# Two-layer token mixer with attention, long convolution, state-space scan and MLP

A Trainium2 kernel in Tile, and a series of changes to it. Each change is traced through the code, then its result is given.

The kernel runs two layers over 512 latent and 256 context tokens, with float32 products made from three float32r matmuls on high and low parts. `load_units` streams weight units in list order through three `raw_p` and four `wsp_p` slots, with `wx` in place of `wsp_p` for the "o" units 0 and 1. Each layer does two attention branches, stores them in `y_d`, then interleaves the generators `hyena`, `ssd` and the modulation sections in `weave`, and ends with the output projection and the MLP. PSUM and SBUF working tiles come from tagged pools pushed and popped per phase. Tile supplies the semaphores, and the order in which the code first writes the tiles of a tag fixes the order in which they get slots.

## The inputs

The reference program's inputs, by name, type and shape:

~~~text
x: float32 [1, 512, 1024]
c: float32 [1, 1024]
ctx: float32 [1, 256, 1024]
c_ctx: float32 [1024]
w_mod: float32 [2, 1024, 6144]
b_mod: float32 [2, 6144]
norm_mix_pre: float32 [2, 1024]
norm_mix_post: float32 [2, 1024]
norm_mlp_pre: float32 [2, 1024]
norm_mlp_post: float32 [2, 1024]
w_in: float32 [2, 1024, 2568]
w_out: float32 [2, 1024, 1024]
ssd_conv_w: float32 [2, 5, 512]
ssd_conv_b: float32 [2, 512]
ssd_a_log: float32 [2, 2, 4]
ssd_dt_bias: float32 [2, 2, 4]
ssd_d: float32 [2, 4]
ssd_norm: float32 [2, 256]
hy_conv_w: float32 [2, 3, 768]
hy_conv_b: float32 [2, 768]
hy_w1: float32 [2, 33, 64]
hy_b1: float32 [2, 64]
hy_freq1: float32 [2, 64]
hy_w2: float32 [2, 64, 64]
hy_b2: float32 [2, 64]
hy_freq2: float32 [2, 64]
hy_w3: float32 [2, 64, 1024]
hy_b3: float32 [2, 1024]
hy_bias: float32 [2, 2, 256]
attn_sink: float32 [2, 4]
q_norm: float32 [2, 64]
k_norm: float32 [2, 64]
mlp_w1: float32 [2, 1024, 4096]
mlp_w2: float32 [2, 4096, 1024]
~~~

## The kernel

This version passes the check below. Parts that the changes do not touch are left out, as marked.

~~~python
import itertools
import math
from contextlib import ExitStack
import numpy as np
import concourse.bass as bass
import concourse.tile as tile
from concourse import mybir
from concourse.masks import make_identity
from concourse._compat import with_exitstack
F32 = mybir.dt.float32
F32R = mybir.dt.float32r
BF16 = mybir.dt.bfloat16
I32 = mybir.dt.int32
AF = mybir.ActivationFunctionType
ALU = mybir.AluOpType
AX = mybir.AxisListType
ADD, SUB, MUL = ALU.add, ALU.subtract, ALU.mult
D = 1024
SEQ = 512
CTX = 256
NTOK = SEQ + CTX
NT = NTOK // 128
DEPTH = 2
HD = 64
EPS = 1e-6
D_FF = 4096
GRID_W = 64
ROPE_THETA = 10000.0
HY_EMB = 33
HY_BANDS = 16
HY_TARGET = 1e-2
HY_MAX_DECAY = math.log(HY_TARGET) / 0.3
HY_MIN_DECAY = math.log(HY_TARGET) / 1.5
OFF_B, OFF_C, OFF_D = 776, 1544, 2056
WU = 264
NEG = -1.0e30
P_CW, P_CB, P_HW, P_HB, P_HBIAS = 0, 20, 24, 42, 48
P_NMIX, P_NMLP, P_BM, P_SN, P_B3 = 52, 60, 68, 100, 102
P_N = 110
R_DTB, R_AL, R_DS, R_SK, R_QN, R_KN, R_N = 0, 8, 16, 20, 24, 88, 152
def hi12(v):
    v = np.ascontiguousarray(v, np.float32)
    u = v.view(np.uint32)
    u = (u + np.uint32(0x7FF) + ((u >> np.uint32(12)) & np.uint32(1))) & np.uint32(0xFFFFF000)
    return u.view(np.float32)
def hilo(v):
    h = hi12(np.asarray(v, np.float64).astype(np.float32))
    lo = hi12((np.asarray(v, np.float64) - h).astype(np.float32))
    return h, lo
def shape_constants():
    out = {}
    for n in (SEQ, CTX):
# ... lines 53 to 57 left out
        F = np.stack([np.cos(th) + sg * np.sin(th), np.cos(th) - sg * np.sin(th)])
# ... lines 59 to 94 left out
    col = np.tile(np.arange(GRID_W, dtype=f32), SEQ // GRID_W)
# ... lines 96 to 109 left out
def layout(inp):
    f = {k: np.ascontiguousarray(v) for k, v in inp.items()}
    L = DEPTH
# ... lines 113 to 121 left out
    def cols(v, n):
        return v.reshape(L, n, 128).transpose(0, 2, 1)
# ... lines 124 to 133 left out
    pp[:, :, P_B3:P_B3 + 8] = cols(f["hy_b3"], 8)
    a["pf"] = np.stack([f[nm].reshape(128) for nm in ("hy_b1", "hy_b2", "hy_freq1", "hy_freq2")], axis=1)
    a["pp"] = pp
    a["rows"] = np.concatenate([f["ssd_dt_bias"].reshape(L, 8), f["ssd_a_log"].reshape(L, 8), f["ssd_d"],
# ... lines 138 to 140 left out
MARKS = None
PRIO_W = 4000
PM = (3, 2, 1)
SF = (5, 6, 8, 8)
W0 = (3, 2)
ME = (4, 1, 2)
EN = (("dve",), ("act", "dve"), ("dve",))
W2 = (1, 1, 2, 1)
W_IN_UNITS = (("dq", [(2056, 256)]), ("dkv", [(2312, 256)]), ("cq", [(1544, 256)]), ("ckv", [(1800, 256)]),
              ("h0", [(776, 256)]), ("h1", [(1032, 256)]), ("h2", [(1288, 256)]),
              ("z", [(0, 256), (768, 8)]), ("x0", [(256, 256)]), ("x1", [(512, 256)]))
def chain(*gens):
    for g in gens:
        yield from g
def cut(x, c0, n):
    return x[0][:, c0:c0 + n] if c0 < SEQ else x[1][:, c0 - SEQ:c0 - SEQ + n]
class K:
    def __init__(self, tc, A, out, taps, ctx, nlayers=DEPTH):
        self.tc, self.nc, self.A, self.out, self.taps = tc, tc.nc, A, out, taps
        self.nl = nlayers
        P = lambda n, b, **kw: ctx.enter_context(tc.tile_pool(name=n, bufs=b, **kw))
        self.cst = P("cst", 1)
        self.lp = P("lp", 1)
        self.raw_p = P("raw", 3)
        self.wsp_p = P("wsp", 4)
        self.t2_p = P("t2", 5)
        self.sm_p = P("sm", 3)
        self.pad = self.sm_p.tile([128, 24], F32, tag="pad", name="pad", bufs=1)
        self.n = 0
        self.st = ""
        self.lab = "setup"
        self.slots = {}
    def weave(self, *gens):
        live = [[g, n, self.st, self.lab] for g, n in gens]
        while live:
            for e in list(live):
                self.st = e[2]
                self.mark(e[3])
                for _ in range(e[1]):
                    if next(e[0], self) is self:
                        live.remove(e)
                        break
                e[2], e[3] = self.st, self.lab
    def do(self, *gens):
        for g in gens:
            for _ in g:
                pass
    def mark(self, label):
        self.lab = label
        if MARKS is not None:
            MARKS.append((label, int(self.nc.get_next_instruction_name().split("-")[-1])))
    def nm(self, s):
        self.n += 1
        return f"{s}_{self.n}"
    def push(self, name, tags, side="left", psum=False):
        kw = dict(space=bass.MemoryType.PSUM) if psum else dict(side=side)
        pool = self.tc.alloc_tile_pool(name=self.nm(name), bufs=1, reuse_waits="tile", **kw)
        for tag, v in tags.items():
            assert tag not in self.slots, tag
            self.slots[tag] = (pool,) + v
        return pool, list(tags)
    def pop(self, h):
        h[0].release()
        for t in h[1]:
            del self.slots[t]
    def a(self, tag, shape=None, dt=None):
        pool, w, d, b = self.slots[tag]
        shape = [128] + list((shape,) if isinstance(shape, int) else shape or (w,))
        assert int(np.prod(shape[1:])) <= w, (tag, shape)
        return pool.tile(shape, dt or d, tag=tag, name=self.nm(tag), bufs=b)
    def t2(self, shape=(128, 512), dt=F32):
        return self.t2_p.tile(list(shape), dt, tag="t", name=self.nm("t"))
    def sm(self, n, dt=F32, tag="s", bufs=None):
        if n > 8:
            bufs = {"s": 4, "ry": 2}.get(tag, 1)
        return self.sm_p.tile([128, n], dt, tag=f"{self.st}{tag}{n}", name=self.nm("s"), bufs=bufs)
    def pg(self):
        return self.a("pg")
    def hi(self, dst, src, eng="act"):
        if eng == "act":
            self.nc.scalar.activation(dst, src, AF.Copy)
        else:
            self.nc.vector.tensor_copy(dst, src)
    def lo(self, dst, src, h):
        self.nc.vector.tensor_tensor(dst, src, h.bitcast(F32), SUB)
    def rsqrt(self, ms, n, w=0):
# ... lines 227 to 242 left out
    def rms_r(self, ss, n, width):
        ms = self.sm(n, F32, "ms", 4)
        self.nc.vector.tensor_scalar(ms, ss, 1.0 / width, EPS, MUL, ADD)
        return self.rsqrt(ms, n)
    def mm3(self, out, ah, al, bh, bl, first, last):
        mm = self.nc.tensor.matmul
        mm(out, ah, bh, start=first, stop=False)
        mm(out, ah, bl, start=False, stop=False)
        mm(out, al, bh, start=False, stop=last)
    def tap(self, name, ap, where=None):
        if name in self.taps:
            o = self.taps[name]
            self.nc.sync.dma_start(o if where is None else o[where], ap)
    def plan(self):
        A, U = self.A, []
        for l in range(self.nl):
# ... lines 259 to 264 left out
            for ab, f, q in self.mlp_order():
# ... lines 266 to 268 left out
                else:
                    U.append(((l, "b", f, q), [[A["mlp_w2"][l][r + 256 * hf:r + 256 * hf + 256, 512 * q:512 * q + 512]]
                                               for hf in range(2)]))
        self.units = U
        self.upos = {k: i for i, (k, _) in enumerate(U)}
        self.utiles = {}
        self.unext = 0
    def mlp_order(self):
        o = [("a", 0, 0), ("a", 0, 1)]
        for f in range(1, 8):
            o += [("a", f, 0), ("b", f - 1, 0), ("b", f - 1, 1), ("a", f, 1)]
        return o + [("b", 7, 0), ("b", 7, 1)]
    def load_units(self, upto, prio=PRIO_W):
        nc = self.nc
        with self.tc.high_priority(offset=prio):
            while self.unext <= min(upto, len(self.units) - 1):
                key, halves = self.units[self.unext]
                hs = []
                for pcs in halves:
                    nk = pcs[0].shape[0] // 128
                    wd = 512 if nk == 2 else 256 if len(pcs) == 1 else WU
                    raw = self.raw_p.tile([128, nk, wd], F32, tag="r", name=self.nm("r"))
                    if key[1] == "o" and key[2] < 2:
                        sp = self.a("wx", (2, nk, wd))
                    else:
                        sp = self.wsp_p.tile([128, 2, nk, wd], F32R, tag="w", name=self.nm("w"))
                    n = 0
                    for ap in pcs:
                        w = ap.shape[1]
                        nc.sync.dma_start(raw[:, :, n:n + w], ap.rearrange("(k p) n -> p k n", p=128))
                        n += w
                    self.hi(sp[:, 0, :, :n], raw[:, :, :n])
                    self.lo(sp[:, 1, :, :n], raw[:, :, :n], sp[:, 0, :, :n])
                    hs.append(sp)
                self.utiles[key] = hs
                self.unext += 1
    def unit(self, *key, ahead=1):
        self.load_units(self.upos[key] + ahead)
        hs = self.utiles[key]
        def w(part, k, c0, n):
            return hs[k // 4][:, part, k % 4, c0:c0 + n]
        return w
    def tform(self, w, c0, XT, block, m=128):
        p = self.pg()
        mm = self.nc.tensor.matmul
        b0, bn = block
        for k in range(8):
            Xh, Xl = cut(XT[0][k], b0, bn), cut(XT[1][k], b0, bn)
            self.mm3(p[:m, :bn], w(0, k, c0, m), w(1, k, c0, m), Xh, Xl, k == 0, k == 7)
        return p
    def nform(self, w, c0, n, XT, t, out):
        for k in range(8):
            xh, xl = cut(XT[0][k], 128 * t, 128), cut(XT[1][k], 128 * t, 128)
            self.mm3(out, xh, xl, w(0, k, c0, n), w(1, k, c0, n), k == 0, k == 7)
    def nform2(self, ws, X, t, out):
        ts = slice(128 * t, 128 * t + 128)
        for k in range(4):
            w = ws[k // 2][:, :, k % 2]
            self.mm3(out, X[k][0][:, ts], X[k][1][:, ts], w[:, 0], w[:, 1], k == 0, k == 3)
    def setup(self):
        nc, A = self.nc, self.A
        self.ident = self.cst.tile([128, 128], F32, name="ident")
        make_identity(nc, self.ident)
        self.identr = self.cst.tile([128, 128], F32R, name="identr")
        nc.vector.tensor_copy(self.identr, self.ident)
        self.cT = self.cst.tile([128, 8, 2], F32, name="cT")
# ... lines 335 to 340 left out
        self.one = self.cst.tile([128, 1], F32, name="one")
        nc.gpsimd.memset(self.one, 1.0)
        self.scT = self.cst.tile([128, 8, 2], F32, name="scT")
        nc.vector.scalar_tensor_tensor(self.scT.rearrange("p k c -> p (k c)"), th, 1.0, ch, ADD, MUL)
        self.jn = self.cst.tile([128, 1024], BF16, name="jn")
        self.pp = []
        for l in range(self.nl):
            t = self.cst.tile([128, P_N], F32, name=f"pp{l}")
            nc.sync.dma_start(t, A["pp"][l])
            self.pp.append(t)
        self.tri = self.cst.tile([128, 5, 128], F32, name="tri")
        self.rope = self.cst.tile([128, 2, 4, 64], F32, name="rope")
        self.wmask = self.cst.tile([128, 384], F32R, name="wmask")
        self.rows = self.cst.tile([128, DEPTH, R_N], F32, name="rows")
        self.xd = self.tc.dram_tile([NTOK, D], F32, name="xd")
        self.us_d = [self.tc.dram_tile([6, 128, NTOK], F32, name=f"us{l}") for l in range(self.nl)]
        self.xb_d = [self.tc.dram_tile([4, 128, NTOK], F32, name=f"xb{l}") for l in range(self.nl)]
        self.sz_d = [self.tc.dram_tile([NTOK, 256], F32, name=f"sz{l}") for l in range(self.nl)]
        self.y_d = [self.tc.dram_tile([4, 128, NTOK], F32, name=f"yy{l}") for l in range(self.nl)]
        self.spec = {(l, n): self.tc.dram_tile([n // 128, 128, 1024], F32, name=f"spec{l}_{n}")
                     for l in range(self.nl) for n in ((SEQ, CTX) if l < DEPTH - 1 else (SEQ,))}
        self.mods = {}
        self.gates = {}
    def setup2(self):
        nc, A = self.nc, self.A
        nc.sync.dma_start(self.tri.rearrange("p a b -> p (a b)"), A["tri"])
        nc.sync.dma_start(self.rope.rearrange("p a b c -> p (a b c)"), A["rope"])
        nc.gpsimd.dma_start(self.wmask, A["wmask"])
        for l in range(self.nl):
            nc.sync.dma_start(self.rows[:, l, :], A["rows"][l:l + 1].to_broadcast([128, R_N]))
    def mod_section(self, l, s):
        self.mark("mod_section")
        nc = self.nc
        self.st = "m"
        p = self.a("pmod" if "pmod" in self.slots else "pn" if "pn" in self.slots else "pg")
        for k in range(8):
            raw = self.a("wm") if "wm" in self.slots else self.raw_p.tile([128, 1024], F32, tag="r", name=self.nm("r"))
            nc.sync.dma_start(raw, self.A["w_mod"][l, 128 * k:128 * k + 128, 1024 * s:1024 * s + 1024])
            for q in range(4):
                nc.tensor.matmul(p[32 * q:32 * q + 2, 0:256], self.scT[:, k, :],
                                 raw[:, 256 * q:256 * q + 256], start=k == 0, stop=k == 7)
            yield
# ... lines 383 to 390 left out
    def mod_sums(self, l, s, hf):
        nc = self.nc
        acc = self.a("x", (2, 512))
        for kp in range(4):
            self.mark("mod_section")
            raw = self.raw_p.tile([128, 2, 512], F32, tag="r", name=self.nm("r"))
# ... lines 397 to 408 left out
    def mod_rows(self, acc):
        nc = self.nc
        p = self.a("pn")
        for r in range(4):
            nc.tensor.matmul(p[32 * r:32 * r + 1, 0:256], self.one, acc[:, r // 2, 256 * (r % 2):256 * (r % 2) + 256],
                             start=True, stop=True)
        ms = [self.t2() for _ in range(2)]
        for r in range(4):
            nc.scalar.activation(ms[r // 2][0:1, 256 * (r % 2):256 * (r % 2) + 256], p[32 * r:32 * r + 1, 0:256], AF.Copy)
        return ms
    def mod_cols(self, l, s, idx, gain=None):
# ... lines 420 to 435 left out
        o = self.lp.tile([128, 8, 2], F32, tag=f"mod{idx}", name=self.nm("mod"), bufs=2)
# ... lines 437 to 444 left out
    def mod_gate_rows(self, l, s, post, hf, ms, d):
        nc = self.nc
        c = 512 * hf
        for src in (self.A["b_mod"][l:l + 1, 1024 * s + c:1024 * s + c + 512], self.A[post][l:l + 1, c:c + 512]):
            rr = self.t2()
            nc.sync.dma_start(rr[0:2], src.to_broadcast([2, 512]))
            for m, pr, _ in ms:
                nc.vector.tensor_tensor(m[pr], m[pr], rr[pr], ADD if src.name == self.A["b_mod"].name else MUL)
        for m, pr, rows in ms:
            nc.gpsimd.dma_start(d[rows if isinstance(rows, slice) else slice(rows, rows + 1), c:c + 512], m[pr])
# ... lines 455 to 468 left out
    def mod_list(self, l):
        return [self.mod_gate(l, 2, "norm_mix_post"), self.mod_cols(l, 3, 2), self.mod_cols(l, 4, 3, P_NMLP),
                self.mod_gate(l, 5, "norm_mlp_post")]
    def mod_first(self, l):
        return [self.mod_cols(l, 0, 0), self.mod_cols(l, 1, 1, P_NMIX)]
    def gate(self, l, s, which):
        t = self.a("gt")
        self.nc.sync.dma_start(t, self.gates[l, s][which:which + 1].to_broadcast([128, 1024]))
        return t
    def pre_norm(self, xs, xrs):
        nc = self.nc
        self.st = "r"
        ss = self.sm(len(xs))
        for i, x in enumerate(xs):
            nc.scalar.activation(self.jn if xrs[i] is x else xrs[i], x, AF.Square, accum_out=ss[:, i:i + 1])
        r = self.rms_r(ss, len(xs), D)
        for i, x in enumerate(xs):
            nc.scalar.activation(xrs[i], x, AF.Copy, scale=r[:, i:i + 1])
    def new_xt(self, halves=(0, 1), need=True):
        return [[(self.a(f"xl{h}"), self.a(f"xc{h}") if need else None) for h in halves for _ in range(4)] for _ in range(2)]
    def push_xt(self, halves=(0, 1), need=True):
        tags = {}
        for h in halves:
            tags[f"xl{h}"] = (SEQ, F32R, 8)
            if need:
                tags[f"xc{h}"] = (CTX, F32R, 8)
        return self.push("xt", tags)
    def pre_pair(self, xr2, pair, XT, a, sh, eng):
        nc = self.nc
        w = 0 if pair < 2 else 1
# ... lines 499 to 531 left out
    def filter_head(self):
# ... lines 533 to 538 left out
        for i in range(2):
            dst = self.a("fh")
            for n, o in seqs:
# ... lines 542 to 544 left out
                MAGIC = 12582912.0
# ... lines 546 to 551 left out
    def filter_tables(self, n):
        big = n == SEQ
        ts = []
        for i in range(4 if big else 1):
            t = self.a("ft")
            self.nc.gpsimd.dma_start(t, self.A["ker%d" % n][i])
            ts.append(t.rearrange("p (a b k) -> p a b k", a=2, b=2) if big else
                      t.rearrange("p (a b c k) -> p a b c k", a=2, b=2, c=2))
        return ts
    def filter_seq(self, l, n, tabs, v=""):
# ... lines 562 to 570 left out
        for o in range(2):
# ... lines 572 to 595 left out
            for cs in range(2):
                X = [self.a("fx" + v, (nb, 256)) for _ in range(2)]
# ... lines 598 to 631 left out
    def conv(self, acc, ps, n, w, b, taps):
        nc = self.nc
        r = taps // 2
        u = self.t2()
        nc.scalar.activation(u[:, :n], ps[:, :n], AF.Copy)
        nc.scalar.activation(acc[:, :n], ps[:, :n], AF.Identity, scale=w[:, r:r + 1], bias=b)
        for j in range(taps):
            s = j - r
            if s == 0:
                continue
            t0, t1 = max(0, -s), n - max(0, s)
            nc.vector.scalar_tensor_tensor(acc[:, t0:t1], u[:, t0 + s:t1 + s], w[:, j:j + 1], acc[:, t0:t1], MUL, ADD)
# ... lines 644 to 657 left out
    def hyena(self, l, n, off, YT):
# ... lines 659 to 665 left out
        def tmp(shape):
            return self.a("hf", shape) if big else self.t2((128,) + shape)
        def bank(tag):
            return self.a(tag if big else "pc")
# ... lines 670 to 672 left out
        for o in range(2):
            ft = {}
            def ftab(sg, tcx, hl, kc):
                i = kc if big else 0
                if i not in ft:
                    ft[i] = self.a("ht")
                    nc.gpsimd.dma_start(ft[i], A["fwd%d" % n][i])
                if big:
                    c0 = 512 * sg + 256 * tcx + 128 * hl
                else:
                    c0 = 512 * sg + 256 * hl + 128 * kc
                return ft[i][:, c0:c0 + 128]
# ... lines 685 to 691 left out
            X = []
            for sg in range(2 if big else 1):
# ... lines 694 to 702 left out
                yield
            def xs(sg, tcx, hl):
                c0 = 256 * (tcx if big else sg)
                return X[sg if big else 0][:, hl, c0:c0 + 256]
            uv = []
            for kc in range(nk):
# ... lines 709 to 722 left out
                af = a.rearrange("p s c -> p (s c)")
                self.hi(u[:, 0], af)
                self.lo(u[:, 1], af, u[:, 0])
                uv.append(u)
                yield
            if big:
                ps = [bank("ph3") for _ in range(2)]
            else:
                p = bank("pc")
                ps = [p[:, 0:n], p[:, n:2 * n]]
            for kc in range(nk):
                tb = self.a("ht")
                nc.gpsimd.dma_start(tb, A["inv%d" % n][kc])
                tb = tb.rearrange("p (a b t) -> p a b t", a=2, b=2)
                for c in range(2):
                    for sg in range(2):
                        cc = 256 * sg + 128 * c
                        po = ps[c][:, 256 * sg:256 * sg + 256] if big else ps[c]
                        self.mm3(po, uv[kc][:, 0, cc:cc + 128], uv[kc][:, 1, cc:cc + 128], tb[:, sg, 0, :], tb[:, sg, 1, :],
                                 kc == 0 and sg == 0 and (big or c == 0), kc == nk - 1 and sg == 1 and (big or c == 1))
                yield
            for c in range(2):
                gate = tmp((n,))
                nc.sync.dma_start(gate, self.us_d[l][2 + 2 * o + c][:, off:off + n])
                yv = tmp((n,))
                p = ps[c]
                if big:
                    dd = tmp((256,))
                    nc.scalar.activation(dd, p[:, 256:512], AF.Copy)
                    nc.vector.tensor_tensor(yv[:, 0:h], p[:, 0:256], dd, ADD)
                    nc.vector.tensor_tensor(yv[:, n - 1:h - 1:-1], p[:, 0:256], dd, SUB)
                    src = yv
                else:
# ... lines 756 to 759 left out
                    nc.vector.tensor_tensor(z[c], yv, gate, MUL)
                else:
                    nc.vector.tensor_tensor(yv, yv, gate, MUL)
                    yh = cut(YT[0][2 + c], off, n)
                    self.hi(yh, yv, "dve")
                    self.lo(cut(YT[1][2 + c], off, n), yv, yh)
                yield
    def ssd_in(self, l, XT):
        self.mark("ssd_in")
        nc = self.nc
        self.st = "g"
        need = l < DEPTH - 1
        lat, cx = (0, SEQ), (SEQ, CTX)
        pp = self.pp[l]
        w = self.unit(l, "z")
        dtr = self.lp.tile([128, NT, 8], F32, tag="dtr", name=self.nm("dtr"))
        for t in range(NT):
            p = self.pg()
            if t < 4 or need:
                self.nform(w, 0, 264, XT, t, p[:, :264])
                th, s = self.t2((128, 256)), self.t2((128, 256))
                nc.scalar.activation(th, p[:, 0:256], AF.Tanh, scale=0.5)
                nc.vector.scalar_tensor_tensor(s, th, 1.0, p[:, 0:256], ADD, MUL)
                nc.gpsimd.dma_start(self.sz_d[l][128 * t:128 * t + 128], s)
                nc.scalar.activation(dtr[:, t, :], p[:, 256:264], AF.Copy)
            else:
                if t == 4:
                    pd = self.tform(w, 256, XT, cx, 8)
                    dtT = self.t2((128, CTX))[:8]
                    nc.scalar.activation(dtT, pd[:8, :CTX], AF.Copy)
                nc.tensor.transpose(p[:, 0:8], dtT[:, 128 * (t - 4):128 * (t - 3)], self.ident[:8, :8])
                nc.scalar.activation(dtr[:, t, :], p[:, 0:8], AF.Copy)
        self.ssd_pre(l, dtr)
        self.mark("ssd_in")
        self.st = "g"
        wh = self.sm(24)
        nc.vector.tensor_scalar(wh, pp[:, P_CW:P_CW + 24], 0.5, None, MUL)
        for q in range(2):
            w = self.unit(l, f"x{q}")
            for c in range(2):
                m = 2 * q + c
                blocks = [lat, cx] if (need or m < 3) else [lat]
                for o0, nn in blocks:
                    p = self.tform(w, 128 * c, XT, (o0, nn))
                    acc, th = self.t2()[:, :nn], self.t2()[:, :nn]
                    self.conv(acc, p, nn, wh[:, 5 * m:5 * m + 5], wh[:, 20 + m:21 + m], 5)
                    nc.scalar.activation(th, acc, AF.Tanh)
                    nc.vector.scalar_tensor_tensor(acc, th, 1.0, acc, ADD, MUL)
                    nc.gpsimd.dma_start(self.xb_d[l][m][:, o0:o0 + nn], acc)
    def ssd_pre(self, l, dtr):
# ... lines 810 to 814 left out
        L = lambda tag, shape: self.lp.tile(shape, F32, tag=tag, name=self.nm(tag))
# ... lines 816 to 839 left out
        E = L("sE", [128, 5, NT, 8])
# ... lines 841 to 852 left out
    def ssd(self, l, YT):
# ... lines 854 to 901 left out
        for seq in (((0, 4),) if not need else ((0, 4), (4, 2))):
            t0, cnt = seq
            ss = self.lp.tile([128, 4], F32, tag="sss", name=self.nm("sss"))
# ... lines 905 to 971 left out
    def strict(self, d):
        return self.tri[:, 3, :] if d == 0 else self.tri[:, 2, :]
    def qkv_in(self, l, br, XT, pre=()):
# ... lines 975 to 978 left out
        V = [self.a("V", (NT, 128)) for _ in range(2)]
        w = {}
        def part(nm, ts):
            if nm not in w:
                w[nm] = self.unit(l, br + nm, ahead=0 if pre else 1)
# ... lines 984 to 1004 left out
    def qk_prep(self, l, br, qk):
# ... lines 1006 to 1011 left out
        if br == "d":
            ss = self.lp.tile([128, NT, 6], F32, tag="dss", name=self.nm("dss"))
# ... lines 1014 to 1019 left out
            r = self.lp.tile([128, NT, 6], F32, tag="drr", name=self.nm("drr"))
# ... lines 1021 to 1023 left out
            else:
# ... lines 1025 to 1029 left out
                nc.vector.tensor_copy(r[:, 4:6, 4:6], rr.rearrange("p (t h) -> p t h", t=2))
        for t in range(NT):
            h0 = h0s[t]
            nh = 6 - h0
            src = qk[t // 2][:, t % 2, 64 * h0:384].rearrange("p (h d) -> p h d", d=64)
            if br == "d":
                nc.vector.tensor_tensor(src, src, r[:, t, h0:6].unsqueeze(2).to_broadcast([128, nh, 64]), MUL)
                if h0 == 0:
                    nc.vector.tensor_tensor(src[:, 0:4], src[:, 0:4],
                                            rows[:, R_QN:R_QN + 64].unsqueeze(1).to_broadcast([128, 4, 64]), MUL)
                nc.vector.tensor_tensor(src[:, nh - 2:nh], src[:, nh - 2:nh],
                                        rows[:, R_KN:R_KN + 64].unsqueeze(1).to_broadcast([128, 2, 64]), MUL)
            if t < 4:
                b = self.a("tP", (6, 2, 32))
                s4 = src.rearrange("p h (s d) -> p h s d", s=2)
                nc.vector.tensor_tensor(b, s4[:, :, ::-1, :],
                                        self.rope[:, 1, t, :].rearrange("p (s d) -> p s d", s=2).unsqueeze(1).to_broadcast([128, 6, 2, 32]), MUL)
                nc.vector.tensor_tensor(src, src, self.rope[:, 0, t, :].unsqueeze(1).to_broadcast([128, 6, 64]), MUL)
                nc.vector.tensor_tensor(src, src, b.rearrange("p h s d -> p h (s d)"), ADD)
    def qk_split(self, l, kv, qk):
        self.mark("qk_split")
        nc = self.nc
        need = l < DEPTH - 1
        QS = [self.a("QK") for _ in range(2)]
        KS = [self.a("QK") for _ in range(2)]
        for pair in range(3):
            SQ, SK = [], []
            for t in (2 * pair, 2 * pair + 1):
                src = qk[t // 2][:, t % 2]
                if t < 4 or need:
                    sq = self.a("sqk", (2, 2, 64))
                    q_ = src[:, 128 * kv:128 * kv + 128].rearrange("p (h d) -> p h d", d=64)
                    self.hi(sq[:, :, 0], q_)
                    self.lo(sq[:, :, 1], q_, sq[:, :, 0])
                    SQ.append(sq)
                sk = self.a("sqk", (2, 2, 64))
                kk = src[:, 256 + 64 * kv:320 + 64 * kv].unsqueeze(1).to_broadcast([128, 2, 64])
                self.hi(sk[:, 0], kk)
                self.lo(sk[:, 1], kk, sk[:, 0])
                SK.append(sk)
            cs = slice(256 * pair, 256 * pair + 256)
            jobs = []
            if SQ:
                jobs += [([q[:, hh] for q in SQ], QS[hh]) for hh in range(2)]
            jobs += [([k_[:, hl] for k_ in SK], KS[hl]) for hl in range(2)]
            for j in range(0, len(jobs), 2):
                p = self.a("pm")
                for jj in range(2):
                    for i in range(2):
                        nc.tensor.transpose(p[:, 256 * jj + 128 * i:256 * jj + 128 * i + 128],
                                            jobs[j + jj][0][i].bitcast(F32).rearrange("p a d -> p (a d)"), self.ident)
                nc.scalar.activation(jobs[j][1][:, cs], p[:, 0:256], AF.Copy)
                nc.vector.tensor_copy(jobs[j + 1][1][:, cs], p[:, 256:512])
        return QS, KS
    def attention(self, l, br, qk, V):
        ops = [self.qk_split(l, kv, qk) for kv in range(2)]
        for kv, (QS, KS) in enumerate(ops):
            self.attend(l, br, kv, QS, KS, V[kv], False)
            if l < DEPTH - 1:
                self.attend(l, br, kv, QS, KS, V[kv], True)
    def attend(self, l, br, kv, QS, KS, V, ctx_part):
        self.mark("attend")
        nc = self.nc
        self.st = "a"
        rows = self.rows[:, l, :]
        win = br == "c"
        qts = (4, 5) if ctx_part else (0, 1, 2, 3)
        nq = 128 * len(qts)
        q0 = 128 * qts[0]
        yt = self.a("yt")
        for hh in range(2):
            h = 2 * kv + hh
            po = self.a("po")
            for pr in range(len(qts) // 2):
                pair = qts[2 * pr:2 * pr + 2]
                Ps = {}
                for t in pair:
# ... lines 1107 to 1132 left out
                    P = self.a("P")
# ... lines 1134 to 1168 left out
        nc.gpsimd.dma_start(self.y_d[l][(0 if win else 2) + kv][:, q0:q0 + nq], yt[:, :nq])
    def gated_norm(self, src, dst, gate):
        nc = self.nc
        self.st = "n"
        ss = self.sm(len(src))
        for i, y in enumerate(src):
            nc.scalar.activation(self.jn if dst[i] is y else dst[i], y, AF.Square, accum_out=ss[:, i:i + 1])
        r = self.rms_r(ss, len(src), D)
        for i, y in enumerate(src):
            nc.vector.scalar_tensor_tensor(dst[i], y, r[:, i:i + 1], gate, MUL, MUL)
    def residual(self, ts, ys, xsrc, last):
        nc = self.nc
        xs = []
        for t, y in zip(ts, ys):
            x = self.a("x")
            nc.sync.dma_start(x, xsrc(t))
            nc.vector.tensor_tensor(x, x, y, ADD)
            nc.gpsimd.dma_start((self.out if last else self.xd)[128 * t:128 * t + 128], x)
            xs.append(x)
        if not last:
            self.pre_norm(xs, ys)
    def x_in(self, l, t):
        if l == 0:
            return self.A["x"][128 * t:128 * t + 128] if t < 4 else self.A["ctx"][128 * t - 512:128 * t - 384]
        return self.xd[128 * t:128 * t + 128]
    QKV_TAGS = {"qk": (768, F32, 5), "V": (768, F32R, 4)}
    def run(self):
# ... lines 1196 to 1208 left out
        def pre(pair):
            self.mark("pre")
            x2 = self.wsp_p.tile([128, 2, 4 * WU], F32, tag="w", name=self.nm("w"))
            xr2 = [x2[:, i, 0:1024] for i in range(2)]
            for i in range(2):
                nc.sync.dma_start(xr2[i], self.x_in(0, 2 * pair + i))
            self.pre_norm(xr2, xr2)
            return xr2
# ... lines 1217 to 1222 left out
        XT = self.new_xt()
        xr += [pre(1), pre(2)]
        for pair in range(3):
            self.mark("pre")
            self.pre_pair(xr[pair], pair, XT, self.mods[0, 1], self.mods[0, 0], EN[0])
        self.load_units(1, 0)
        if self.nl > 1:
            self.do(self.filter_seq(1, SEQ, tb))
        self.do(self.filter_seq(0, CTX, self.filter_tables(CTX)))
        self.setup2()
        self.qkv = self.qkv_in(0, "d", XT)
        self.pop(pp)
        self.pop(pf)
        for l in range(self.nl):
            XT, XTp, fa = self.layer(l, XT, XTp, fa)
    def layer(self, l, XT, XTp, fa):
        nc = self.nc
        need = l < DEPTH - 1
        nt = NT if need else 4
        n = 128 * nt
        more = l + 1 < self.nl
        ra = self.push("attR", {"P": (768, F32, 4), "tA": (512, F32, 1), "tP": (384, F32, 2), "yt": (512, F32, 1),
                                "QK": (768, F32R, 8), "pt": (1024, F32R, 2), "sqk": (256, F32R, 4)}, "right")
        pp = self.push("ppA", {"ps": (1024, F32, PM[2]), "po": (512, F32, 1), "pm": (512, F32, PM[0]), "pg": (512, F32, PM[1])}, psum=True)
        for br in "dc":
            if br == "c":
                self.qkv = self.qkv_in(l, br, XT)
            qk, V = self.qkv
            self.qk_prep(l, br, qk)
            self.attention(l, br, qk, V)
        self.hyena_in(l, XT)
        self.ssd_in(l, XT)
# ... lines 1255 to 1258 left out
        yp = self.push_xt((0,), need)
        sd = self.push("ssd", {"sb": (768, F32, 1), "sc": (2 * n, F32, 1), "sx": (768, F32, 3), "st": (768, F32, 2),
                               "sf": (512, F32, SF[0] if need else SF[2]), "sy": (256, F32, 3 if need else 6), "sz": (256, F32, 4)}, "right")
        hyt = {"hz": (512, F32, 2), "hf": (512, F32, SF[1] if need else SF[3]), "ht": (1024, F32R, 3 if need else 6), "hx": (1024, F32R, 2),
               "hu": (1024, F32R, 4)}
        if need:
            hyt.update({"hzc": (256, F32, 2), "hxc": (1024, F32R, 1), "huc": (1024, F32R, 2)})
        hy = self.push("hy", hyt, "right")
        pp = self.push("ppB", {"ps": (512, F32, 1), "psd": (512, F32, 2), "ph2": (512, F32, 1 if need else 2),
                               "ph3": (512, F32, 2), "pc": (512, F32, 1), "pg": (512, F32, 1)}, psum=True)
        YT = self.new_xt((0,), need)
        self.load_units(self.upos[l, "o", 3])
        hys = [(self.hyena(l, SEQ, 0, YT), W2[0])]
        mods = self.mod_list(l)[0 if l == 0 else ME[0]:3 if l == 0 and more else 9]
        if need:
            hys.append((self.hyena(l, CTX, SEQ, YT), W2[3]))
        if l + 1 < self.nl:
            mods += self.mod_first(l + 1)[:ME[1]]
        self.weave(*hys, (self.ssd(l, YT), W2[1]), (chain(*mods), W2[2]))
        self.pop(pp)
        self.pop(hy)
        self.pop(sd)
        yb = self.push_xt((1,), need)
        fin = self.push("fin", {"ya": (1024, F32, nt), "x": (1024, F32, 2), "gt": (1024, F32, 2 if need else 1),
                                "tn": (256, F32, 2)}, "right")
        wx = self.push("wx", {"wx": (2048, F32R, 4)}, "right")
        pn = self.push("ppN", {"pn": (512, F32, 2)}, psum=True)
        pp = self.push("ppC", {"py": (1024, F32, 3)}, psum=True)
        self.mark("ysplit")
        yb4 = self.new_xt((1,), need)
        YT = [YT[i] + yb4[i] for i in range(2)]
        for c in range(4):
            for o, nn in ((0, SEQ), (SEQ, CTX)) if need else ((0, SEQ),):
                y_ = self.t2()[:, :nn]
                nc.sync.dma_start(y_, self.y_d[l][c][:, o:o + nn])
                yh = cut(YT[0][4 + c], o, nn)
                self.hi(yh, y_, "dve")
                self.lo(cut(YT[1][4 + c], o, nn), y_, yh)
        for i in range(2):
            for c in range(8):
                for o, nn in ((0, SEQ), (SEQ, CTX)) if need else ((0, SEQ),):
                    self.tap(f"yt{l}_{i}", cut(YT[i][c], o, nn).bitcast(F32), (slice(128 * c, 128 * c + 128), slice(o, o + nn)))
        ys = [self.a("ya") for _ in range(nt)]
        def place(lc, pairs):
            new = [[self.a(f"x{lc}{h}") for h in range(2) for _ in range(4)] for _ in range(2)]
            for i in range(2):
                XT2[i][:] = [(x, None) for x in new[i]] if lc == "l" else [(x[0], y) for x, y in zip(XT2[i], new[i])]
            return [lambda t=t: self.pre_pair(ys[t:t + 2], t // 2, XT2, self.mods[l, 3], self.mods[l, 2], EN[1]) for t in pairs]
        XT2, todo = [[], []], []
        for t in range(0, nt, 2):
            self.w_out(l, YT, ys, t)
            self.residual((t, t + 1), ys[t:t + 2], lambda i: self.x_in(l, i), False)
            if t == 2:
                todo = place("l", (0, 2))
# ... lines 1313 to 1320 left out
        self.pop(wx)
        hp = self.push("H", {"H": (n, F32R, 12)}, "right")
        pp = self.push("ppM", {"pg": (512, F32, 6)}, psum=True)
        r = self.mlp(l, XT2, (yb, yp), nt, more, todo[0])
        self.pop(hp)
        self.pop(fin)
        if more:
            fa = self.push("qkv", self.QKV_TAGS)
            self.qkv = self.qkv_in(l + 1, "d", r[0], r[2])
        self.pop(pp)
        self.pop(pn)
        return r[0], r[1], fa
    def w_out(self, l, YT, ys, t0):
        self.mark("w_out")
        order = (2, 3, 1, 0)
        if t0 == 0:
            for kp in order:
                self.unit(l, "o", kp, ahead=0)
        if t0 in (0, 4):
            self.gt = self.gate(l, 2, t0 // 4)
        py = []
        for t in (t0, t0 + 1):
            p = self.a("py")
            for q in range(2):
                for kp in order:
                    for k in range(2):
                        w = self.utiles[l, "o", kp][q][:, :, k]
                        yh, yl = (cut(YT[i][2 * kp + k], 128 * t, 128) for i in range(2))
                        self.mm3(p[:, 512 * q:512 * q + 512], yh, yl, w[:, 0], w[:, 1],
                                 kp == order[0] and k == 0, kp == order[-1] and k == 1)
            py.append(p)
            self.tap(f"y{l}", p, slice(128 * t, 128 * t + 128))
        self.gated_norm(py, ys[t0:t0 + 2], self.gt)
    def mlp(self, l, XT, XTp, nt, more, rest):
        nc = self.nc
        blocks = [(0, 512), (512, 256)] if nt == NT else [(0, 512)]
        H = {}
        def heads(f, ws):
            hs = [(w, c, self.a("H"), self.a("H")) for w in ws for c in range(2)]
            H.setdefault(f, []).extend(x[2:] for x in hs)
            return hs
        def up(hs, blocks):
            self.mark("mlp1")
            for o, nn in blocks:
                for w, c, hh, hl in hs:
                    p = self.tform(w, 128 * c, XT, (o, nn))
                    r = self.t2()[:, :nn]
                    nc.scalar.activation(r, p[:, :nn], AF.Relu)
                    nc.scalar.activation(hh[:, o:o + nn], r, AF.Square)
                    nc.vector.tensor_tensor(r, r, r, MUL)
                    self.lo(hl[:, o:o + nn], r, hh[:, o:o + nn])
        hs = heads(0, [self.unit(l, "a", 0, q, ahead=0) for q in range(2)])
        b0 = blocks if nt == NT else [(0, 256), (256, 256)]
# ... lines 1374 to 1426 left out
        return XTn, XTp, pre
    def finish(self, l, ya, H, nt):
        nc = self.nc
        self.st = "n"
# ... lines 1431 to 1456 left out
@with_exitstack
def build(ctx, tc, A, out, taps=None, nlayers=DEPTH):
    K(tc, A, out, taps or {}, ctx, nlayers).run()
def kernel(**inputs):
    import concourse.bacc as bacc
    from concourse.bass_utils import run_bass_kernel_spmd
    a = layout({k: np.asarray(v) for k, v in inputs.items()})
    nc = bacc.Bacc("TRN2", target_bir_lowering=False, num_devices=1)
    A = {k: nc.dram_tensor(f"in_{k}_dram", v.shape, mybir.dt.from_np(v.dtype), kind="ExternalInput").ap()
         for k, v in a.items()}
    out = nc.dram_tensor("out_0_dram", (SEQ, D), F32, kind="ExternalOutput").ap()
    with tile.TileContext(nc) as tc:
        build(tc, A, out)
    r = run_bass_kernel_spmd(nc, [{f"in_{k}_dram": v for k, v in a.items()}], core_ids=[0])
    return r.results[0]["out_0_dram"].reshape(1, SEQ, D)
~~~

## The check

Each version is built for the chip and then run in the instruction-level simulator with its race detector on. The run must end, and the outputs must be finite and agree with the reference within bounds. A version can fail by a data race (a PSUM bank conflict among them), a semaphore race, a deadlock, NaN or inf, wrong values, a read of memory that it has not written, or a refusal by the build. The simulator fills memory that was never written with NaN and refuses most reads of bytes that still belong to an earlier tile. Tile gives a tile its slot at its first write; tiles of one tag take their slots in the order in which the code first writes them, while other ready work may be reordered; a deadlock over slots is found when the kernel is built.

## Change 1, to the kernel above

~~~diff
--- before.py
+++ after.py
@@ -165,7 +165,6 @@
         self.wsp_p = P("wsp", 4)
         self.t2_p = P("t2", 5)
         self.sm_p = P("sm", 3)
-        self.pad = self.sm_p.tile([128, 24], F32, tag="pad", name="pad", bufs=1)
         self.n = 0
         self.st = ""
         self.lab = "setup"
@@ -286,7 +285,7 @@
                 hs = []
                 for pcs in halves:
                     nk = pcs[0].shape[0] // 128
-                    wd = 512 if nk == 2 else 256 if len(pcs) == 1 else WU
+                    wd = WU if nk == 4 else 512
                     raw = self.raw_p.tile([128, nk, wd], F32, tag="r", name=self.nm("r"))
                     if key[1] == "o" and key[2] < 2:
                         sp = self.a("wx", (2, nk, wd))
@@ -1046,43 +1045,41 @@
                                         self.rope[:, 1, t, :].rearrange("p (s d) -> p s d", s=2).unsqueeze(1).to_broadcast([128, 6, 2, 32]), MUL)
                 nc.vector.tensor_tensor(src, src, self.rope[:, 0, t, :].unsqueeze(1).to_broadcast([128, 6, 64]), MUL)
                 nc.vector.tensor_tensor(src, src, b.rearrange("p h s d -> p h (s d)"), ADD)
-    def qk_split(self, l, kv, qk):
+    def qk_split(self, l, qk):
         self.mark("qk_split")
         nc = self.nc
         need = l < DEPTH - 1
-        QS = [self.a("QK") for _ in range(2)]
-        KS = [self.a("QK") for _ in range(2)]
-        for pair in range(3):
-            SQ, SK = [], []
-            for t in (2 * pair, 2 * pair + 1):
-                src = qk[t // 2][:, t % 2]
-                if t < 4 or need:
-                    sq = self.a("sqk", (2, 2, 64))
-                    q_ = src[:, 128 * kv:128 * kv + 128].rearrange("p (h d) -> p h d", d=64)
-                    self.hi(sq[:, :, 0], q_)
-                    self.lo(sq[:, :, 1], q_, sq[:, :, 0])
-                    SQ.append(sq)
-                sk = self.a("sqk", (2, 2, 64))
-                kk = src[:, 256 + 64 * kv:320 + 64 * kv].unsqueeze(1).to_broadcast([128, 2, 64])
-                self.hi(sk[:, 0], kk)
-                self.lo(sk[:, 1], kk, sk[:, 0])
-                SK.append(sk)
-            cs = slice(256 * pair, 256 * pair + 256)
-            jobs = []
-            if SQ:
-                jobs += [([q[:, hh] for q in SQ], QS[hh]) for hh in range(2)]
-            jobs += [([k_[:, hl] for k_ in SK], KS[hl]) for hl in range(2)]
-            for j in range(0, len(jobs), 2):
+        QS = [[self.a("QK") for _ in range(2)] for _ in range(2)]
+        KS = [[self.a("QK") for _ in range(2)] for _ in range(2)]
+        lo, hi = slice(0, 64), slice(64, 128)
+        for t0, cnt in ((0, 4), (4, 2)):
+            n = 128 * cnt
+            cs = slice(128 * t0, 128 * t0 + n)
+            src = [qk[t // 2][:, t % 2] for t in range(t0, t0 + cnt)]
+            def turned(c0):
                 p = self.a("pm")
-                for jj in range(2):
-                    for i in range(2):
-                        nc.tensor.transpose(p[:, 256 * jj + 128 * i:256 * jj + 128 * i + 128],
-                                            jobs[j + jj][0][i].bitcast(F32).rearrange("p a d -> p (a d)"), self.ident)
-                nc.scalar.activation(jobs[j][1][:, cs], p[:, 0:256], AF.Copy)
-                nc.vector.tensor_copy(jobs[j + 1][1][:, cs], p[:, 256:512])
-        return QS, KS
+                for i in range(cnt):
+                    nc.tensor.transpose(p[:, 128 * i:128 * i + 128], src[i][:, c0:c0 + 128], self.ident)
+                return p
+            p = turned(256)
+            for kv in range(2):
+                r = slice(64 * kv, 64 * kv + 64)
+                H, L = KS[kv]
+                for d in (lo, hi):
+                    nc.scalar.activation(H[d, cs], p[r, :n], AF.Copy)
+                for d in (lo, hi):
+                    nc.vector.tensor_tensor(L[d, cs], p[r, :n], H[r, cs].bitcast(F32), SUB)
+            if t0 == 0 or need:
+                for kv in range(2):
+                    p = turned(128 * kv)
+                    for hh in range(2):
+                        r = slice(64 * hh, 64 * hh + 64)
+                        Q = QS[kv][hh]
+                        nc.scalar.activation(Q[lo, cs], p[r, :n], AF.Copy)
+                        nc.vector.tensor_tensor(Q[hi, cs], p[r, :n], Q[lo, cs].bitcast(F32), SUB)
+        return list(zip(QS, KS))
     def attention(self, l, br, qk, V):
-        ops = [self.qk_split(l, kv, qk) for kv in range(2)]
+        ops = self.qk_split(l, qk)
         for kv, (QS, KS) in enumerate(ops):
             self.attend(l, br, kv, QS, KS, V[kv], False)
             if l < DEPTH - 1:
@@ -1242,7 +1239,7 @@
         n = 128 * nt
         more = l + 1 < self.nl
         ra = self.push("attR", {"P": (768, F32, 4), "tA": (512, F32, 1), "tP": (384, F32, 2), "yt": (512, F32, 1),
-                                "QK": (768, F32R, 8), "pt": (1024, F32R, 2), "sqk": (256, F32R, 4)}, "right")
+                                "QK": (768, F32R, 8), "pt": (1024, F32R, 2)}, "right")
         pp = self.push("ppA", {"ps": (1024, F32, PM[2]), "po": (512, F32, 1), "pm": (512, F32, PM[0]), "pg": (512, F32, PM[1])}, psum=True)
         for br in "dc":
             if br == "c":
~~~

The change rewrites `qk_split` to transpose raw `qk` columns for both heads at once and split high and low parts while copying `pm` out, drops `sqk` and `pad`, and simplifies `wd`. Two things are to be checked: whether `QS` and `KS` hold each part on the partitions `attend` expects, and whether the `QK` slots, now first written `KS` before `QS`, are always freed in time.

The removed code transposed `sq[:, hh]`, high 64 then low 64, so `QS[hh]` held high on partitions 0–63 and low on 64–127; `KS[0]` held high twice and `KS[1]` low twice. Now `Q[lo, cs]` takes `p[r, :n]` rounded to F32R and `Q[hi, cs]` the remainder. `H` gets the key rows on both halves before `L` subtracts `H[r, cs]` on both. The layout agrees. Each subtraction has one PSUM and one SBUF input, so the hang in the Trainium skill ("VectorE: DVE Perf Modes"), which needs two SBUF tensor inputs in different quadrants, does not apply.

A branch writes 4 + 4 = 8 `QK` tiles into 8 slots. The code places every `attend` of branch "d" before the first `QK` write of "c", and none of them reads a tile of "c", so each slot frees in either order. Each `pm` is copied out before the next `turned`, with three slots.

`wd` is 264 for `nk` 4 and 512 for `nk` 2; the largest piece sums, 256 + 8 and 512, fit, and only columns `:n` are filled. No remaining printed line names `sqk` or `pad`.

Verdict: it passes the check.

Result: the version passed the check.

## Change 2, on top of change 1

~~~diff
--- before.py
+++ after.py
@@ -147,8 +147,8 @@
 EN = (("dve",), ("act", "dve"), ("dve",))
 W2 = (1, 1, 2, 1)
 W_IN_UNITS = (("dq", [(2056, 256)]), ("dkv", [(2312, 256)]), ("cq", [(1544, 256)]), ("ckv", [(1800, 256)]),
-              ("h0", [(776, 256)]), ("h1", [(1032, 256)]), ("h2", [(1288, 256)]),
-              ("z", [(0, 256), (768, 8)]), ("x0", [(256, 256)]), ("x1", [(512, 256)]))
+              ("z", [(0, 256), (768, 8)]), ("x0", [(256, 256)]), ("x1", [(512, 256)]),
+              ("h0", [(776, 256)]), ("h1", [(1032, 256)]), ("h2", [(1288, 256)]))
 def chain(*gens):
     for g in gens:
         yield from g
@@ -165,6 +165,7 @@
         self.wsp_p = P("wsp", 4)
         self.t2_p = P("t2", 5)
         self.sm_p = P("sm", 3)
+        self.pad = self.sm_p.tile([128, 24], F32, tag="pad", name="pad", bufs=1)
         self.n = 0
         self.st = ""
         self.lab = "setup"
@@ -285,7 +286,7 @@
                 hs = []
                 for pcs in halves:
                     nk = pcs[0].shape[0] // 128
-                    wd = WU if nk == 4 else 512
+                    wd = 512 if nk == 2 else 256 if len(pcs) == 1 else WU
                     raw = self.raw_p.tile([128, nk, wd], F32, tag="r", name=self.nm("r"))
                     if key[1] == "o" and key[2] < 2:
                         sp = self.a("wx", (2, nk, wd))
~~~

The change moves the `z`, `x0` and `x1` entries of `W_IN_UNITS` ahead of `h0`, `h1` and `h2`, and restores `pad` and the three-way `wd`. Two things are to be checked: whether the restored `wd` covers every column each unit loads, and whether the four `wsp_p` slots can be freed in the new load order while `layer` calls `hyena_in` before `ssd_in`.

`wd` is 512 where `nk` is 2, 256 for a single piece and `WU` = 264 for `z`, whose pieces are 256 + 8. Every loaded column fits.

An input unit has two halves, since `w` picks `hs[k // 4]`, so it takes two of the four `wsp_p` slots. `qkv_in` calls `unit` with `ahead` 1, so asking for `ckv` now also loads `z`: two slots. `hyena_in` then asks for `h0`, and `load_units` walks the list: `x0` takes the other two slots, and the first `hi` of `x1` needs a fifth. `h0` stands behind `x1`. The three `raw_p` slots fill with both halves of `x1` and the first of `h0`, so the next load stops too.

The slots of `z` free only when `nform` in `ssd_in` has read them. Those products write `pg` tiles, which in code order follow the `pg` tiles of `hyena_in`. Those need `h0`, `h0` needs `x1` to get its slots, `x1` needs the slots of `z`, and `z` needs a `pg` behind `hyena_in`. The circle is closed and the build deadlocks.

Verdict: it deadlocks.

Result: the version deadlocked.

~~~text
DeadlockException: Deadlock detected!
Tile w_900_3906 (needed by I-3908, InstActivation from kernel.py::221) is waiting for a slot of tag 'w' of pool 'wsp' (bufs=4); all of that tag's slots are held by w_648_2856, w_650_2862, w_896_3896, w_898_3901.
Tile r_905_3920 (needed by I-3922, InstDMACopy from kernel.py::298) is waiting for a slot of tag 'r' of pool 'raw' (bufs=3); all of that tag's slots are held by r_899_3905, r_901_3910, r_903_3915.
If the tiles on a line above must be live at the same time, raise bufs= for their tag or give some of them another tag.
  line 1466, in kernel: with tile.TileContext(nc) as tc:
~~~

## Change 3, to the kernel above

~~~diff
--- before.py
+++ after.py
@@ -1,6 +1,6 @@
 import itertools
 import math
-from contextlib import ExitStack
+from contextlib import ExitStack, nullcontext
 import numpy as np
 import concourse.bass as bass
 import concourse.tile as tile
@@ -171,15 +171,16 @@
         self.lab = "setup"
         self.slots = {}
     def weave(self, *gens):
-        live = [[g, n, self.st, self.lab] for g, n in gens]
+        live = [[g[0], g[1], self.st, self.lab, g[2] if len(g) > 2 else 0] for g in gens]
         while live:
             for e in list(live):
                 self.st = e[2]
                 self.mark(e[3])
-                for _ in range(e[1]):
-                    if next(e[0], self) is self:
-                        live.remove(e)
-                        break
+                with self.tc.high_priority(offset=e[4]) if e[4] else nullcontext():
+                    for _ in range(e[1]):
+                        if next(e[0], self) is self:
+                            live.remove(e)
+                            break
                 e[2], e[3] = self.st, self.lab
     def do(self, *gens):
         for g in gens:
@@ -357,6 +358,7 @@
         self.xb_d = [self.tc.dram_tile([4, 128, NTOK], F32, name=f"xb{l}") for l in range(self.nl)]
         self.sz_d = [self.tc.dram_tile([NTOK, 256], F32, name=f"sz{l}") for l in range(self.nl)]
         self.y_d = [self.tc.dram_tile([4, 128, NTOK], F32, name=f"yy{l}") for l in range(self.nl)]
+        self.part = [[self.tc.dram_tile([128, D], F32, name=f"part{l}_{t}") for t in range(NT)] for l in range(self.nl)]
         self.spec = {(l, n): self.tc.dram_tile([n // 128, 128, 1024], F32, name=f"spec{l}_{n}")
                      for l in range(self.nl) for n in ((SEQ, CTX) if l < DEPTH - 1 else (SEQ,))}
         self.mods = {}
@@ -740,7 +742,8 @@
                         po = ps[c][:, 256 * sg:256 * sg + 256] if big else ps[c]
                         self.mm3(po, uv[kc][:, 0, cc:cc + 128], uv[kc][:, 1, cc:cc + 128], tb[:, sg, 0, :], tb[:, sg, 1, :],
                                  kc == 0 and sg == 0 and (big or c == 0), kc == nk - 1 and sg == 1 and (big or c == 1))
-                yield
+                if big:
+                    yield
             for c in range(2):
                 gate = tmp((n,))
                 nc.sync.dma_start(gate, self.us_d[l][2 + 2 * o + c][:, off:off + n])
@@ -763,7 +766,8 @@
                     yh = cut(YT[0][2 + c], off, n)
                     self.hi(yh, yv, "dve")
                     self.lo(cut(YT[1][2 + c], off, n), yv, yh)
-                yield
+                if big or c == 1:
+                    yield
     def ssd_in(self, l, XT):
         self.mark("ssd_in")
         nc = self.nc
@@ -1268,13 +1272,13 @@
                                "ph3": (512, F32, 2), "pc": (512, F32, 1), "pg": (512, F32, 1)}, psum=True)
         YT = self.new_xt((0,), need)
         self.load_units(self.upos[l, "o", 3])
-        hys = [(self.hyena(l, SEQ, 0, YT), W2[0])]
+        hys = [(self.hyena(l, SEQ, 0, YT), W2[0], PRIO_W)]
         mods = self.mod_list(l)[0 if l == 0 else ME[0]:3 if l == 0 and more else 9]
         if need:
             hys.append((self.hyena(l, CTX, SEQ, YT), W2[3]))
         if l + 1 < self.nl:
             mods += self.mod_first(l + 1)[:ME[1]]
-        self.weave(*hys, (self.ssd(l, YT), W2[1]), (chain(*mods), W2[2]))
+        self.weave(*hys, (self.ssd(l, YT), W2[1], 2000), (chain(*mods), W2[2]), (self.w_part(l, nt), 1))
         self.pop(pp)
         self.pop(hy)
         self.pop(sd)
@@ -1284,21 +1288,9 @@
         wx = self.push("wx", {"wx": (2048, F32R, 4)}, "right")
         pn = self.push("ppN", {"pn": (512, F32, 2)}, psum=True)
         pp = self.push("ppC", {"py": (1024, F32, 3)}, psum=True)
-        self.mark("ysplit")
-        yb4 = self.new_xt((1,), need)
-        YT = [YT[i] + yb4[i] for i in range(2)]
-        for c in range(4):
-            for o, nn in ((0, SEQ), (SEQ, CTX)) if need else ((0, SEQ),):
-                y_ = self.t2()[:, :nn]
-                nc.sync.dma_start(y_, self.y_d[l][c][:, o:o + nn])
-                yh = cut(YT[0][4 + c], o, nn)
-                self.hi(yh, y_, "dve")
-                self.lo(cut(YT[1][4 + c], o, nn), y_, yh)
-        for i in range(2):
-            for c in range(8):
-                for o, nn in ((0, SEQ), (SEQ, CTX)) if need else ((0, SEQ),):
-                    self.tap(f"yt{l}_{i}", cut(YT[i][c], o, nn).bitcast(F32), (slice(128 * c, 128 * c + 128), slice(o, o + nn)))
         ys = [self.a("ya") for _ in range(nt)]
+        for t in range(nt):
+            nc.sync.dma_start(ys[t], self.part[l][t])
         def place(lc, pairs):
             new = [[self.a(f"x{lc}{h}") for h in range(2) for _ in range(4)] for _ in range(2)]
             for i in range(2):
@@ -1330,15 +1322,33 @@
         self.pop(pp)
         self.pop(pn)
         return r[0], r[1], fa
+    def w_part(self, l, nt):
+        self.mark("w_part")
+        nc = self.nc
+        self.st = "o"
+        for t in range(nt):
+            y = self.t2((128, 4, 128))
+            nc.sync.dma_start(y, self.y_d[l][:, :, 128 * t:128 * t + 128].rearrange("c p t -> p c t"))
+            Y = self.raw_p.tile([128, 2, 4, 128], F32R, tag="r", name=self.nm("r"))
+            self.hi(Y[:, 0], y)
+            self.lo(Y[:, 1], y, Y[:, 0])
+            for q in range(2):
+                p = self.a("pc" if l < DEPTH - 1 else "pg")
+                for c in (2, 3, 0, 1):
+                    w = self.utiles[l, "o", 2 + c // 2][q][:, :, c % 2]
+                    self.mm3(p, Y[:, 0, c], Y[:, 1, c], w[:, 0], w[:, 1], c == 2, c == 1)
+                o = self.t2()
+                nc.scalar.activation(o, p, AF.Copy)
+                nc.gpsimd.dma_start(self.part[l][t][:, 512 * q:512 * q + 512], o)
+                yield
     def w_out(self, l, YT, ys, t0):
         self.mark("w_out")
-        order = (2, 3, 1, 0)
+        order = (1, 0)
         if t0 == 0:
             for kp in order:
                 self.unit(l, "o", kp, ahead=0)
         if t0 in (0, 4):
             self.gt = self.gate(l, 2, t0 // 4)
-        py = []
         for t in (t0, t0 + 1):
             p = self.a("py")
             for q in range(2):
@@ -1348,9 +1358,9 @@
                         yh, yl = (cut(YT[i][2 * kp + k], 128 * t, 128) for i in range(2))
                         self.mm3(p[:, 512 * q:512 * q + 512], yh, yl, w[:, 0], w[:, 1],
                                  kp == order[0] and k == 0, kp == order[-1] and k == 1)
-            py.append(p)
-            self.tap(f"y{l}", p, slice(128 * t, 128 * t + 128))
-        self.gated_norm(py, ys[t0:t0 + 2], self.gt)
+            nc = self.nc
+            nc.vector.tensor_tensor(ys[t], p, ys[t], ADD)
+        self.gated_norm(ys[t0:t0 + 2], ys[t0:t0 + 2], self.gt)
     def mlp(self, l, XT, XTp, nt, more, rest):
         nc = self.nc
         blocks = [(0, 512), (512, 256)] if nt == NT else [(0, 512)]
~~~

The change adds a woven generator `w_part` that stores the attention half of the output projection in `part` for `w_out` to add, gives `weave` optional priorities, and removes some context-side `hyena` yields. Two things are to be checked: whether `w_part` and the other generators can share `pc`, `t2` and `raw_p` slots without a circular wait, and whether `part` plus `order = (1, 0)` covers every product once.

At layer 0 the context `hyena` and `w_part` both use the one `pc` slot. `w_part` writes `p`, copies it to `o` and stores `o` before its `yield`. The context call takes `p = bank("pc")`, runs its `kc` passes and both `c` passes, and yields only at `c == 1`, so its `pc`, `gate` and `yv` are all closed when another generator runs. `w_part` opens one `t` of five at a time. `Y` stays open over one yield and `mod_section` reads each `raw` before its own: two of three `r` slots. At layer 1 `w_part` uses `pg`, and `mod_list(1)[4:9]` is empty. Each of these waits is for readers earlier in the code; priority only reorders ready work.

`y_d[l][c]` is row block 4 + `c`, and `utiles[l, "o", 2 + c // 2]` with `c % 2` is its weight. The order 2, 3, 0, 1 starts at `c == 2` and stops at `c == 1`. `order = (1, 0)` covers blocks 0–3, so all eight enter once. Both `q` halves fill `part` before `ys` loads it, and `gated_norm` squares into `self.jn` because `dst[i] is y`.

Verdict: it passes the check.

Result: the version passed the check.

## Change 4, to the kernel above

~~~diff
--- before.py
+++ after.py
@@ -1,6 +1,6 @@
 import itertools
 import math
-from contextlib import ExitStack
+from contextlib import ExitStack, nullcontext
 import numpy as np
 import concourse.bass as bass
 import concourse.tile as tile
@@ -171,15 +171,16 @@
         self.lab = "setup"
         self.slots = {}
     def weave(self, *gens):
-        live = [[g, n, self.st, self.lab] for g, n in gens]
+        live = [[g[0], g[1], self.st, self.lab, g[2] if len(g) > 2 else 0] for g in gens]
         while live:
             for e in list(live):
                 self.st = e[2]
                 self.mark(e[3])
-                for _ in range(e[1]):
-                    if next(e[0], self) is self:
-                        live.remove(e)
-                        break
+                with self.tc.high_priority(offset=e[4]) if e[4] else nullcontext():
+                    for _ in range(e[1]):
+                        if next(e[0], self) is self:
+                            live.remove(e)
+                            break
                 e[2], e[3] = self.st, self.lab
     def do(self, *gens):
         for g in gens:
@@ -1268,7 +1269,7 @@
                                "ph3": (512, F32, 2), "pc": (512, F32, 1), "pg": (512, F32, 1)}, psum=True)
         YT = self.new_xt((0,), need)
         self.load_units(self.upos[l, "o", 3])
-        hys = [(self.hyena(l, SEQ, 0, YT), W2[0])]
+        hys = [(self.hyena(l, SEQ, 0, YT), W2[0], PRIO_W)]
         mods = self.mod_list(l)[0 if l == 0 else ME[0]:3 if l == 0 and more else 9]
         if need:
             hys.append((self.hyena(l, CTX, SEQ, YT), W2[3]))
~~~

The change lets `weave` take an optional priority offset per generator and runs the `SEQ` call of `hyena` under `high_priority(offset=PRIO_W)`. Two things are to be checked: whether `weave` still steps, removes and restores the state of each generator with the longer entries, and whether the raised priority leaves every slot shared with `ssd`, the context `hyena` and the mods free of a circular wait.

Each entry is now `[g[0], g[1], self.st, self.lab, offset]`, so `e[0]` to `e[3]` keep their places and `e[4]` is 4000 for the `SEQ` call and 0 elsewhere. `next(e[0], self)` returns `self` at the end; `live.remove(e)` acts while the loop walks the copy `list(live)`, and `break` leaves only the inner loop. `e[2], e[3]` are stored after the `with`. A turn is still one `SEQ`, one context, one `ssd` and two mod steps.

An offset changes which ready instruction goes first; the first writes of a tag keep code order. The `SEQ` call takes `hf` and `ph3` where the context call takes `t2` tiles and `pc`, so a `pc` kept open over a yield meets no second printed user. Both use `ht`, with three slots: the context keeps `ft[0]` open, the `SEQ` call opens one table per `kc`, and each `tb` is read before its yield, which makes two. The mods are chained, so they keep one `pg` open. `gate` and `yv` close before each yield. The earliest unfinished instruction therefore finds its slot released, and no circle forms.

Verdict: it passes the check.

Result: the version passed the check.

## Change 5, on top of change 3

~~~diff
--- before.py
+++ after.py
@@ -176,11 +176,10 @@
             for e in list(live):
                 self.st = e[2]
                 self.mark(e[3])
-                with self.tc.high_priority(offset=e[4]) if e[4] else nullcontext():
-                    for _ in range(e[1]):
-                        if next(e[0], self) is self:
-                            live.remove(e)
-                            break
+                for _ in range(e[1]):
+                    if next(e[0], self) is self:
+                        live.remove(e)
+                        break
                 e[2], e[3] = self.st, self.lab
     def do(self, *gens):
         for g in gens:
@@ -287,7 +286,7 @@
                 hs = []
                 for pcs in halves:
                     nk = pcs[0].shape[0] // 128
-                    wd = 512 if nk == 2 else 256 if len(pcs) == 1 else WU
+                    wd = WU if nk == 4 else 512
                     raw = self.raw_p.tile([128, nk, wd], F32, tag="r", name=self.nm("r"))
                     if key[1] == "o" and key[2] < 2:
                         sp = self.a("wx", (2, nk, wd))
~~~

The change removes the `high_priority` block from `weave`, so the offsets kept in `e[4]` are no longer used, and simplifies `wd` to `WU` or 512. Two things are to be checked: whether the woven generators, `w_part` included, can share `pc`, `t2` and `raw_p` slots at equal priority without a circular wait, and whether every unit's pieces and readers fit the new `wd`.

Tiles of one tag are first written in code order whatever their priority, so the slot order follows the `weave` steps, and those are still `e[1]` steps per turn. `w_part` writes `pc`, copies it to `o` and stores `o` before each `yield`. For the context `hyena`, `if big` skips the yield in the inverse loop and `if big or c == 1` skips the one after `c == 0`, so its `pc` is written and fully read inside one step. In the printed lines the single slot is not open when the other asks.

`y` is closed by `lo` before `o` is written, so `w_part` has one `t` open of five and none at a yield. `Y` is open over the yield between its two `q`, and `mod_section` adds one `raw` that its four matmuls read before their yield: two of three `r` slots. None of these waits points at a later line, so losing the offsets closes no circle.

For `nk` 4, `wd` becomes 264, which holds `z` at 256 + 8 and the 256-column units; `nk` 2 stays at 512. `hi` and `lo` fill `:n`, and `w` reads columns by `c0` and `n`, so the unused eight are not read. The slot size was already set by 264.

Verdict: it passes the check.

Result: the version passed the check.

## Change 6, on top of change 3

~~~diff
--- before.py
+++ after.py
@@ -766,8 +766,7 @@
                     yh = cut(YT[0][2 + c], off, n)
                     self.hi(yh, yv, "dve")
                     self.lo(cut(YT[1][2 + c], off, n), yv, yh)
-                if big or c == 1:
-                    yield
+                yield
     def ssd_in(self, l, XT):
         self.mark("ssd_in")
         nc = self.nc
~~~

The change makes `hyena` yield after each `c` of its final loop for the context sequence too, where it previously yielded only after `c == 1`. Two things are to be checked: whether the single `pc` slot, with the `t2` tiles, can still pass between the context `hyena` and `w_part` without a circular wait, and whether `weave` restores `st` and `lab` correctly at the added yield.

At layer 0 the tag `pc` has one slot. The context call's `p` holds both results, `p[:, 0:n]` for `c` = 0 and `p[:, n:2 * n]` for `c` = 1, so it is open until the `c == 1` pass has read it into `yv`. The new `yield` after `c == 0` hands over with `p` open. By the printed yields this is the context call's fourth step, one for `X` and two for `kc` before it, while `w_part` has 2 · 6 = 12, so `w_part` is still live.

In that turn `w_part` issues matmuls into its own `pc`, then `o = self.t2()` from it. Only afterwards does the code reach `c == 1`, whose `gate` and `yv` are also `t` tiles. First writes of a tag keep code order, so they stand behind `o`, however many of the five slots are free. `o` needs `w_part`'s `pc`; that needs the one slot; the slot needs the `c == 1` read into `yv`; `yv` stands behind `o`. The circle is closed.

`weave` saves `e[2]` and `e[3]` after every turn, so `st` and `lab` are right at the added yield. The build deadlocks on `pc`.

Verdict: it deadlocks.

Result: the version deadlocked.

~~~text
DeadlockException: Deadlock detected!
Tile pg_1209_5550 (needed by I-5553, InstMatmult from kernel.py::382) is waiting for a slot of tag 'pg' of pool 'ppB_1083' (bufs=1); all of that tag's slots are held by pg_1128_5188.
Tile pc_1189_5469 (needed by I-5470, InstMatmult from kernel.py::250) is waiting for a slot of tag 'pc' of pool 'ppB_1083' (bufs=1); all of that tag's slots are held by pc_1178_5409.
Tile ht_1310_6080 (needed by I-6081, InstDMACopy from kernel.py::737) is waiting for a slot of tag 'ht' of pool 'hy_1082' (bufs=3); all of that tag's slots are held by ht_1238_5679, ht_1285_5941, ht_1286_5955.
If the tiles on a line above must be live at the same time, raise bufs= for their tag or give some of them another tag.
  line 1477, in kernel: with tile.TileContext(nc) as tc:
~~~

## Change 7, on top of change 3

~~~diff
--- before.py
+++ after.py
@@ -742,8 +742,7 @@
                         po = ps[c][:, 256 * sg:256 * sg + 256] if big else ps[c]
                         self.mm3(po, uv[kc][:, 0, cc:cc + 128], uv[kc][:, 1, cc:cc + 128], tb[:, sg, 0, :], tb[:, sg, 1, :],
                                  kc == 0 and sg == 0 and (big or c == 0), kc == nk - 1 and sg == 1 and (big or c == 1))
-                if big:
-                    yield
+                yield
             for c in range(2):
                 gate = tmp((n,))
                 nc.sync.dma_start(gate, self.us_d[l][2 + 2 * o + c][:, off:off + n])
@@ -766,8 +765,7 @@
                     yh = cut(YT[0][2 + c], off, n)
                     self.hi(yh, yv, "dve")
                     self.lo(cut(YT[1][2 + c], off, n), yv, yh)
-                if big or c == 1:
-                    yield
+                yield
     def ssd_in(self, l, XT):
         self.mark("ssd_in")
         nc = self.nc
@@ -1288,6 +1286,7 @@
         wx = self.push("wx", {"wx": (2048, F32R, 4)}, "right")
         pn = self.push("ppN", {"pn": (512, F32, 2)}, psum=True)
         pp = self.push("ppC", {"py": (1024, F32, 3)}, psum=True)
+        yb4 = self.new_xt((1,), need)
         ys = [self.a("ya") for _ in range(nt)]
         for t in range(nt):
             nc.sync.dma_start(ys[t], self.part[l][t])
@@ -1326,6 +1325,7 @@
         self.mark("w_part")
         nc = self.nc
         self.st = "o"
+        n = 0
         for t in range(nt):
             y = self.t2((128, 4, 128))
             nc.sync.dma_start(y, self.y_d[l][:, :, 128 * t:128 * t + 128].rearrange("c p t -> p c t"))
~~~

The change restores the unconditional yields in the inverse loop and final loop of `hyena`, and adds an unused `yb4` in `layer` and an unused `n` in `w_part`. Two things are to be checked: whether the unwritten `yb4` tiles leave the `xl1` and `xc1` slots available to `place`, and whether the context `hyena` and `w_part` can share `pc` and `t2` across the added yields without a circular wait.

`yb4 = self.new_xt((1,), need)` makes `xl1` and `xc1` tiles that nothing writes. A tile gets its slot at its first write, so these take none, and the 2 · 4 = 8 `xl1` tiles of `place` fit the eight slots. `n = 0` in `w_part` is not used.

At layer 0 the context `hyena` takes the only `pc` slot with `p = bank("pc")`, writes it at `kc` = 0 and now yields with `p` open; its readers stand in the later `c` loop. `w_part`, which has 2 · 6 = 12 steps and is still live, then issues its step: matmuls into a second `pc`, then `o = self.t2()` from it. The code reaches the context call's `gate` and `yv`, both `t` tiles, only after that.

First writes of `t` keep code order, so `gate` and `yv` wait for `o`. `o` waits for the `pc` of `w_part`, that one for the single slot, and the slot for the read of `ps[c]` into `yv`. The circle is closed at the first inverse yield. The restored yield after `c == 0` opens the same circle again with `p[:, n:2 * n]` still unread, but the code meets it later. The build deadlocks on `pc`.

Verdict: it deadlocks.

Result: the version deadlocked.

~~~text
DeadlockException: Deadlock detected!
Tile pg_1205_5540 (needed by I-5543, InstMatmult from kernel.py::382) is waiting for a slot of tag 'pg' of pool 'ppB_1083' (bufs=1); all of that tag's slots are held by pg_1128_5188.
Tile pc_1186_5450 (needed by I-5451, InstMatmult from kernel.py::250) is waiting for a slot of tag 'pc' of pool 'ppB_1083' (bufs=1); all of that tag's slots are held by pc_1178_5409.
Tile ht_1396_6486 (needed by I-6487, InstDMACopy from kernel.py::681) is waiting for a slot of tag 'ht' of pool 'hy_1082' (bufs=3); all of that tag's slots are held by ht_1275_5905, ht_1327_6157, ht_1344_6244.
If the tiles on a line above must be live at the same time, raise bufs= for their tag or give some of them another tag.
  line 1478, in kernel: with tile.TileContext(nc) as tc:
~~~
